# A change to a kernel

A Trainium2 kernel in raw Bass. Each change is traced through the code before it is run; then its result is given, and at the end why.

## The inputs

From the reference program:

~~~python
D_MODEL = 2048
BATCH = 1
SEQ = 256
DEPTH = 1
N_META = 16
CONV_CH = D_MODEL
CONV_WIDTH = 31
GLA_HEADS = 4
GLA_DK = D_MODEL // 2 // GLA_HEADS
GLA_DV = D_MODEL // GLA_HEADS
GLA_GATE_RANK = 16
GLA_TAU = 16.0
GLA_CHUNK = 64
PEER_HEADS = 8
PEER_NKEYS = 128
PEER_N = PEER_NKEYS * PEER_NKEYS
PEER_DK = 256
PEER_TOPK = 16
PEER_TOKEN_BLOCK = 128
EPS = 1e-6
COL_CONV = 2 * CONV_CH
COL_Q = GLA_HEADS * GLA_DK
COL_K = GLA_HEADS * GLA_DK
COL_V = GLA_HEADS * GLA_DV
COL_R = GLA_HEADS * GLA_DV
COL_A = GLA_GATE_RANK
COL_MERGE = 2 * D_MODEL
COL_TOTAL = COL_CONV + COL_Q + COL_K + COL_V + COL_R + COL_A + COL_MERGE
N_MEM = 256
N_MIXERS = 2
EXPAND = 2
INNER = EXPAND * D_MODEL
XA_HEADS = 4
XA_WIDTH = INNER // 4
XA_DIM = XA_WIDTH // XA_HEADS
MIX_WIDTH = INNER - XA_WIDTH
DN_HEAD_DIM = 128
DN_V_HEADS = MIX_WIDTH // DN_HEAD_DIM
DN_QK_HEADS = DN_V_HEADS // 2
DN_QK_WIDTH = DN_QK_HEADS * DN_HEAD_DIM
DN_CONV = 4
DN_CHUNK = 64
SB_HEAD_DIM = 128
SB_BLOCK = 128
def setup_inputs(seed=0):
    out = dict(first_inputs(seed))
    for name, value in second_inputs(seed + 1).items():
        if name != "x":
            out[name + "_2"] = value
    return out
def setup_inputs(seed=0):
    import zlib
    import numpy as np
    out = dict(_drawn_inputs(seed))
    spreads = {}
    factors = {'conv_ln_g': 2.966,
     'conv_ln_b': 3.087,
     'gla_norm_g': 3.449,
     'norm_g_2': 3.802,
     'mem_norm_g_2': 8.0,
     'xa_q_norm_g_2': 8.0,
     'xa_k_norm_g_2': 8.0,
     'dn_out_norm_g_2': 6.136}
    for name, (base, spread) in spreads.items():
        noise = np.random.default_rng([zlib.crc32(name.encode()), seed]).standard_normal(out[name].shape)
        drawn = base * np.exp(spread * noise) if base else spread * noise
        out[name] = __import__('jax').numpy.asarray(drawn.astype(out[name].dtype))
    for name, factor in factors.items():
        out[name] = (out[name] * factor).astype(out[name].dtype)
    return out
~~~

## The kernel

This version passes the check below. Parts that the changes do not touch are left out, as marked.

~~~python
import itertools
import math
from contextlib import ExitStack, contextmanager
import concourse.bass as bass
from concourse import mybir
F32 = mybir.dt.float32
U32 = mybir.dt.uint32
ALU = mybir.AluOpType
ACT = mybir.ActivationFunctionType
AX = mybir.AxisListType
ds = bass.ds
P = 128
D = 2048
KT = D // P
TX = 256
NM = 16
T = NM + TX
MT = TX // P
EPS = 1e-6
PW = 256
RING = 4
TPP = PW // P
BANKS = 8
BANK = 512
# ... lines 25 to 27 left out
GH, GDK, GDV, GRANK = 4, 256, 512, 16
# ... lines 29 to 32 left out
C_A = C_R + GH * GDV
C_MERGE = C_A + GRANK
QKT = GH * GDK // P
GC = 128
GTAU = 16.0
GSUB = 16
PH, NKEY, PTOP = 8, 128, 16
# ... lines 40 to 44 left out
CQKV = 2 * KH * DH + VH * DH
C_AB = CQKV
C_XQ = CQKV + 2 * VH
# ... lines 48 to 51 left out
INNER = 2 * D
# ... lines 53 to 56 left out
                     ("gla_norm_g", 16), ("norm2_g", 16)):
    PAR[_name] = (0, _at, _rows)
    _at += _rows
_at = 0
for _name, _rows in (("mem_norm_g_2", 16), ("norm_g_2", 16), ("xa_q_norm_g_2", 2), ("xa_k_norm_g_2", 2),
# ... lines 62 to 67 stand in the diff
    def sem(name):
        handle = nc.alloc_semaphore(name=name)
        scopes[-1].append(handle)
        return handle
    @contextmanager
    def phase():
        with ExitStack() as c:
            scopes.append([])
# ... lines 76 to 85 left out
    with outer:
        def tensor(name, shape, dt=F32):
            return outer.enter_context(nc.sbuf_tensor(name, shape, dt))
        PS = outer.enter_context(nc.psum_tensor("PS", [P, BANKS, BANK], F32))
        ring = tensor("ring", [P, RING, KT, PW])
# ... lines 91 to 103 left out
        slot_loaded = [sem(f"slot_loaded{s}") for s in range(RING)]
        tile_ready = sem("tile_ready")
        def load_turn(sp, source, i, g0):
            for s in range(RING):
                sp.wait_ge(tile_ready, TPP * (g0 + s + 1) + i * TPI)
                sp.dma_start(ring[:, s, :, :], source(s, i)).then_inc(slot_loaded[s], 16)
        def panels(w, first):
            return lambda s, i: w[first + s + i * RING]
        wout_panel, wq_panel = panels(a["w_out"], 0), panels(a["peer_wq"], 0)
        G_WO, G_WQ, G_DN = 0, 8, 16
        WQ_END = TPI + TPP * G_DN
        def spot(at, *shape):
            return shaped(mem[:, at:at + math.prod(shape)], shape)
        def ring_spot(at, *shape):
# ... lines 118 to 135 stand in the diff
        rT, bT, S = spot(16896, KT, TX), spot(20992, NT, T), spot(23168, NT, GDV)
        kd, qe, qs = spot(27264, NT, GC), spot(28288, NT, GC), spot(29312, NT, GC)
        kdt, vt, o_tok = spot(30336, NT, P), spot(31360, GH, GDV), spot(33408, GH, GDV)
        ref, dec = spot(35456, NT, NSUB), spot(35520, NT, 1)
        ssn, rsn = spot(35528, GH), spot(35532, 2, GH)
        h_tok, mem_tok = spot(0, MT, D), spot(16640, MT, D)
        keyT, grow = spot(31488, 2 * PH, P), spot(33536, D)
        x_in, m_in, k_in, g_in = (sem(n) for n in ("x_in", "mem_in", "keys_in", "norm2_in"))
        xtok, sq, cw = spot(16896, MT, D), spot(4096, D), spot(7168, CONV_W * KT)
        metaT, metaQ, scale_of = spot(20992, KT, NM), spot(21248, KT, NM), spot(21504, T)
        by_row, meta_sum = spot(21776, MT, P), spot(22032, NM)
        gate, hp, acc = spot(16896, 4, T), spot(17984, 4, HPAD + T), spot(19128, 4, TX)
        sums, ls, sqb = spot(20152, 2, TX), spot(23168, NT, T), spot(23168, KT, TX)
        wa2, wal = mem[0:GRANK, 31360:32384], spot(32384, KT, GRANK)
        alT, keep = mem[0:GRANK, 32640:32640 + T], spot(32912, T)
        kdm, ss = spot(33408, NT, NM), spot(35540, 3, MT)
        gm, prod = spot(30336, 4, TX), spot(20992, 4, TX)
        TRI = NT // 2 * GSUB * NSUB * (NSUB + 1) // 2
        ks_f = [ring_spot(10240 + half * TRI, TRI) for half in range(2)]
        attS, vm = ring_spot(10240 + 2 * TRI, GH, GC), ring_spot(10752 + 2 * TRI, KT, NM)
        caus, stat = ring_spot(11008 + 2 * TRI, GC), ring_spot(11136 + 2 * TRI, 2, TX)
        assert 11136 + 2 * TRI + 2 * TX <= 4 * 4096
        mu, rstd = stat[:, 0, :], stat[:, 1, :]
        def ks(half, sub):
            w = (sub + 1) * GSUB
# ... lines 161 to 166 stand in the diff
            (meta_in, x0_in, x1_in, xt_in, par_in, tap_in, wal_in, id_done, consts, masks, sq_done, sq_dve, rt_done, rs_done,
             by_row_ready, meta_sums, rows_done, scale_ready, xs_done, tile_fin,
# ... lines 169 to 175 stand in the diff
                "z_ready", "z_out", "lg", "z_chain", "b_ready", "diffs", "exps", "muls", "kq_out", "v_out", "r_out",
# ... lines 177 to 183 stand in the diff
                def _(sp):
                    sp.dma_start(metaT, a["meta_turned"]).then_inc(meta_in, 16)
                    sp.dma_start(par[:, :, :], a["params"][:, 0:2, :]).then_inc(par_in, 16)
                    sp.dma_start(xtok[:, 0, :], a["x"][0, 0:P, :]).then_inc(x0_in, 16)
                    sp.dma_start(xtok[:, 1, :], a["x"][0, P:2 * P, :]).then_inc(x1_in, 16)
                    sp.dma_start(xT, a["tokens_turned"]).then_inc(xt_in, 16)
# ... lines 190 to 203 stand in the diff
                            for m in range(MT):
                                sp.dma_start(mem_tok[:, m, :], a["mem_2"][0, m * P:(m + 1) * P, :]).then_inc(m_in, 16)
# ... lines 206 to 212 stand in the diff
                def _(pool):
                    nc.gpsimd.memset(ones[:, :], 1.0).then_inc(id_done, 1)
                    nc.gpsimd.memset(eps_c[:, :], EPS).then_inc(id_done, 1)
                    pool.wait_ge(id_done, 2)
                    nc.gpsimd.affine_select(out=ident[:, :], in_=ones[:, :], compare_op=ALU.is_equal, fill=0.0,
# ... lines 218 to 224 left out
                    nc.gpsimd.memset(keep[:, NM:T].rearrange("p (c n) -> p c n", n=GC)[:, :, 0:1], 0.0).then_inc(consts, 1)
# ... lines 226 to 228 left out
                    for k in range(KT):
                        pool.wait_ge(taps_done, conv_done(k))
                        if k == 0:
                            nc.gpsimd.tensor_copy(sums[:, 0, :], conv_y[:, 0, :]).then_inc(lsum, 1)
                        else:
                            pool.wait_ge(lsum, k)
                            nc.gpsimd.tensor_tensor(sums[:, 0, :], sums[:, 0, :], conv_y[:, k, :], ALU.add).then_inc(lsum, 1)
                    pool.wait_ge(squared, 1)
                    for k in range(1, KT):
                        if k > 1:
# ... lines 239 to 244 stand in the diff
                    def bank_free(n):
                        kind, t = first[n]
                        if kind == "a":
                            pe.wait_ge(glu, t + 1)
                        elif kind == "b":
                            pe.wait_ge(gate_ready, t + 1)
                        elif kind == "k":
                            pe.wait_ge(kq_out, t + 1)
                        elif kind == "q":
                            pe.wait_ge(kq_out, NT + t + 1)
                        elif kind == "v":
                            pe.wait_ge(v_out, 2 * t + 2)
                        elif kind == "r":
                            pe.wait_ge(r_out, t + 1)
                        elif kind == "m":
                            pe.wait_ge(m_out, t + 1)
                        elif kind == "y":
                            pe.wait_ge(y_out, t + 1)
                        elif kind == "g":
                            pe.wait_ge(m_out, KT + t + 1)
                        else:
                            pe.wait_ge(o_mul, t + 1)
                    def stream(upto):
                        for n in range(at[0], upto):
                            kind, t = first[n]
                            pe.wait_ge(ft_in[slot_of[n]], 16 * (nth_in[n] + 1))
                            if n >= 4:
                                bank_free(n - 4)
                            if t == 0 and kind == "y":
                                pe.wait_ge(conv_act, KT)
                            if t == 0 and kind == "o":
                                pe.wait_ge(ot_out, MT * KT)
                            wide = kind in "abkv"
                            for k in range(KT):
                                if n == 0:
                                    pe.wait_ge(xs_done, k + 1)
                                if wide:
                                    x = xT[:, k, :]
                                elif kind == "y":
                                    x = conv_y[:, k, :]
                                elif kind == "o":
# ... lines 286 to 295 stand in the diff
                            last = nc.tensor.matmul(PS[0:GRANK, 0, 0:T], wal[:, k, :], xT[:, k, :], start=(k == 0),
                                                    stop=(k == KT - 1))
                        last.then_inc(al_ready, 1)
                    def decays(half):
# ... lines 300 to 303 left out
                        for t in range(4 * half, 4 * half + 4):
                            nc.tensor.matmul(PS[:, t % 4, 0:T], wa2[:, t * P:(t + 1) * P], alT, start=True,
# ... lines 306 to 326 left out
                    def state_products(n, half, L):
                        if half == 0:
                            pe.wait_ge(vt_out, n + 1)
                            pe.wait_ge(kt_out, n + 1)
                            if n:
                                pe.wait_ge(o_out, GH)
# ... lines 333 to 336 left out
                        last.then_inc(s_done, 1)
# ... lines 338 to 349 left out
                    def outputs(n):
# ... lines 351 to 354 left out
                        else:
                            pe.wait_ge(ot_out, KT)
# ... lines 357 to 360 left out
                        last.then_inc(o_done, 1)
                    def out_transposes(n):
                        pe.wait_ge(o_out, GH * (n + 1))
# ... lines 364 to 368 left out
                        last.then_inc(ot_done, 1)
# ... lines 370 to 372 left out
                    nc.tensor.matmul(PS[:, 0, 0:NM], ones[:, :], meta_sum, start=True, stop=True).then_inc(meta_sums, 1)
# ... lines 374 to 385 left out
                    pe.wait_ge(z_out, NT)
# ... lines 387 to 412 left out
                    stream(76)
                    state_products(1, 1, GC)
                    stream(77)
                    v_transposes(2, lambda e: vT[:, e, GC:2 * GC], GC)
                    stream(78)
                    scores(1, 0)
                    stream(79)
                    scores(1, 1)
                    stream(82)
                    out_transposes(0)
                    stream(84)
# ... lines 424 to 430 stand in the diff
                    def evict_to(upto):
                        for n in range(at[0], upto):
                            kind, t = first[n]
                            src = PS[:, 4 + n % 4, :]
                            if kind not in "yo":
                                act.wait_ge(tile_fin, n + 1)
                            if kind == "k":
                                nc.scalar.activation(kq[:, t, :], src[:, 0:T], ACT.Copy).then_inc(kq_out, 1)
                            elif kind == "q":
                                nc.scalar.activation(kq[:, NT + t, NM:T], src[:, 0:TX], ACT.Copy).then_inc(kq_out, 1)
                            elif kind == "v":
                                nc.scalar.activation(vm[:, t, :], src[:, 0:NM], ACT.Copy).then_inc(v_out, 1)
# ... lines 443 to 460 stand in the diff
                        act.wait_ge(kt_done, n + 1)
                        nc.scalar.activation(kdt[0:L, :, :], PS[0:L, 0:2, :].rearrange("p b (t n) -> p (b t) n", n=P),
                                             ACT.Copy).then_inc(kt_out, 1)
                    def vt_evict(n, L):
                        act.wait_ge(vt_done, n + 1)
                        nc.scalar.activation(vt[0:L, :, :], PS[0:L, 0:4, :], ACT.Copy).then_inc(vt_out, 1)
                    def o_norm(n):
                        act.wait_ge(o_done, n + 1)
                        if n:
                            act.wait_ge(ot_done, n)
                        for h in range(GH):
                            nc.scalar.activation(o_tok[:, h, :], PS[:, h, :], ACT.Square, accum_out=ssn[:, h:h + 1]).then_inc(o_squares, 1)
                        act.wait_ge(o_squares, GH * (n + 1))
                        nc.scalar.activation(rsn[:, 0, :], ssn, ACT.Sqrt, bias=eps_c[:, :], scale=1.0 / GDV).then_inc(o_roots, 1)
                    def o_evict(n):
                        act.wait_ge(o_inv, n + 1)
                        for h in range(GH):
                            nc.scalar.activation(o_tok[:, h, :], PS[:, h, :], ACT.Copy, scale=rsn[:, 1, h:h + 1]).then_inc(o_out, 1)
# ... lines 479 to 481 left out
                    nc.scalar.activation(scale_of[:, 0:NM], PS[:, 0, 0:NM], ACT.Sqrt, bias=eps_c[:, :], scale=1.0 / D).then_inc(rt_done, 1)
# ... lines 483 to 486 left out
                    nc.scalar.activation(ss[:, 1, :], ss[:, 0, :], ACT.Sqrt, bias=eps_c[:, :], scale=1.0 / D).then_inc(rt_done, 1)
                    act.wait_ge(rows_done, 1)
                    nc.scalar.activation(scale_of[:, NM:T], PS[:, 1, 0:TX], ACT.Copy).then_inc(scale_ready, 1)
                    for j in range(KT):
                        act.wait_ge(tile_fin, 2 * j + 2)
                        if j >= 4:
                            act.wait_ge(glu, j - 3)
                        nc.scalar.activation(gate[:, j % 4, :], PS[:, 4 + (2 * j + 1) % 4, 0:T], ACT.Sigmoid).then_inc(gate_ready, 1)
                    act.wait_ge(al_ready, 1)
                    nc.scalar.activation(alT, PS[0:GRANK, 0, 0:T], ACT.Copy).then_inc(al_out, 1)
# ... lines 497 to 503 left out
                    act.wait_ge(z_out, NT)
# ... lines 505 to 520 left out
                    nc.scalar.activation(sqb, conv_y, ACT.Square).then_inc(squared, 1)
                    evict_to(52)
                    act.wait_ge(var_done, 1)
                    nc.scalar.activation(rstd, PS[:, 1, 0:TX], ACT.Sqrt, bias=eps_c[:, :], scale=1.0 / D).then_inc(root, 1)
                    evict_to(54)
                    act.wait_ge(normed, 1)
                    for k in range(KT):
                        nc.scalar.activation(conv_y[:, k, :], conv_y[:, k, :], ACT.Silu, bias=pcol("conv_ln_b", k),
                                             scale=pcol("conv_ln_g", k)).then_inc(conv_act, 1)
# ... lines 530 to 536 left out
                    act.wait_ge(s_done, 2)
# ... lines 538 to 540 left out
                    evict_to(74)
# ... lines 542 to 546 left out
                    fade(ks_f[1], ks_f[1], exps)
                    fade(qe, bT[:, :, NM + GC:T], exps)
                    evict_to(77)
                    act.wait_ge(s_done, 4)
                    vt_evict(2, GC)
# ... lines 552 to 558 stand in the diff
                    def evict_to(upto):
                        for n in range(at[0], upto):
                            kind, t = first[n]
                            src = PS[:, 4 + n % 4, 0:TX]
                            if kind == "y":
# ... lines 564 to 578 stand in the diff
                            dve.wait_ge(taps_done, conv_done(j - 4))
                        nc.vector.tensor_tensor(hp[:, j % 4, HPAD:], PS[:, 4 + 2 * j % 4, 0:T], gate[:, j % 4, :],
                                                ALU.mult).then_inc(glu, 1)
                    def chunk_diffs(n):
                        t0 = NM + n * GC
# ... lines 584 to 587 left out
                        dve.wait_ge(zchain, 2 + NT + n)
                        for sub in range(NSUB):
                            w = (sub + 1) * GSUB
                            r = ref[:, :, sub:sub + 1]
                            for half in range(2):
                                tt = slice(NT // 2 * half, NT // 2 * (half + 1))
                                nc.vector.tensor_tensor(ks(half, sub), r[:, tt, :].broadcast_to([P, NT // 2, w]), b[:, tt, 0:w],
                                                        ALU.subtract).then_inc(diffs, 1)
# ... lines 596 to 609 left out
                    def mask(n, half):
# ... lines 611 to 613 left out
                        if n and half == 0:
                            dve.wait_ge(o_done, 1)
                        for sub in range(NSUB):
                            w = (sub + 1) * GSUB
                            cols = slice(sub * GSUB, w)
# ... lines 619 to 622 left out
                    def o_inverse(n):
                        dve.wait_ge(o_roots, n + 1)
                        nc.vector.reciprocal(rsn[:, 1, :], rsn[:, 0, :]).then_inc(o_inv, 1)
                    def state(n, half):
                        dve.wait_ge(s_done, 2 * n + half + 1)
# ... lines 628 to 634 left out
                    def out_evict(n):
                        dve.wait_ge(ot_done, n + 1)
                        if n == 0:
                            dve.wait_ge(r_out, KT)
                        for e in range(KT):
                            cols = slice(n * GC, (n + 1) * GC)
                            nc.vector.scalar_tensor_tensor(oT[:, e, cols], PS[:, e // 4, (e % 4) * P:(e % 4 + 1) * P],
                                                           pcol("gla_norm_g", e), rT[:, e, cols], ALU.mult, ALU.mult).then_inc(ot_out, 1)
# ... lines 643 to 645 left out
                    nc.vector.tensor_reduce(meta_sum, metaQ.rearrange("p k n -> p n k"), axis=AX.X, op=ALU.add).then_inc(sq_dve, 1)
# ... lines 647 to 651 left out
                    nc.vector.reciprocal(scale_of[:, 0:NM], scale_of[:, 0:NM]).then_inc(rs_done, 1)
# ... lines 653 to 662 left out
                    for k in range(KT):
                        nc.vector.scalar_tensor_tensor(xT[:, k, :], xT[:, k, :], pcol("norm1_g", k), scale_of, ALU.mult,
                                                       ALU.mult).then_inc(xs_done, 1)
# ... lines 666 to 672 left out
                    for g in range(KT // 2):
                        dve.wait_ge(glu, 2 * g + 2)
                        for tap in range(CONV_W):
                            for j in (2 * g, 2 * g + 1):
                                src = hp[:, j % 4, tap:tap + TX]
# ... lines 678 to 691 left out
                    nc.vector.scalar_tensor_tensor(bT, bT, 0.0, ls, ALU.min, ALU.subtract).then_inc(zchain, 1)
                    dve.wait_ge(zchain, 1)
                    for t in range(NT):
                        nc.vector.tensor_tensor_scan(bT[:, t, :], keep, bT[:, t, :], 0.0, ALU.mult, ALU.add).then_inc(zchain, 1)
                    dve.wait_ge(zchain, 1 + NT)
                    nc.vector.tensor_tensor(kdm, bT[:, :, NM - 1:NM].broadcast_to([P, NT, NM]), bT[:, :, 0:NM],
                                            ALU.subtract).then_inc(diffs, 1)
                    nc.vector.tensor_tensor(kd, bT[:, :, NM + GC - 1:NM + GC].broadcast_to([P, NT, GC]), bT[:, :, NM:NM + GC],
                                            ALU.subtract).then_inc(diffs, 1)
                    chunk_diffs(0)
                    dve.wait_ge(mean_done, 1)
                    nc.vector.tensor_scalar(mu, PS[:, 0, 0:TX], 1.0 / D, None, ALU.mult).then_inc(mu_ready, 1)
                    dve.wait_ge(mu_ready, 1)
                    nc.vector.tensor_tensor(conv_y, conv_y, mu.unsqueeze(1).broadcast_to([P, KT, TX]), ALU.subtract).then_inc(centred, 1)
                    dve.wait_ge(exps, 7)
                    dve.wait_ge(kq_out, 2 * NT)
                    nc.vector.tensor_tensor(kdm, kdm, kq[:, 0:NT, 0:NM], ALU.mult).then_inc(muls, 1)
                    nc.vector.tensor_tensor(kd, kd, kq[:, 0:NT, NM:NM + GC], ALU.mult).then_inc(muls, 1)
# ... lines 710 to 717 left out
                    nc.vector.tensor_tensor(conv_y, conv_y, rstd.unsqueeze(1).broadcast_to([P, KT, TX]), ALU.mult).then_inc(normed, 1)
# ... lines 719 to 734 left out
                    mask(1, 1)
                    evict_to(82)
                    out_evict(0)
                    evict_to(84)
# ... lines 739 to 745 stand in the diff
        CG, GU, KU, UT, BANKS_U, PG, PB = D - CD, D - CU, CU // P, 4, 4, 4, 3
        W0, W1 = ring_spot(0, NKEY // LO, P, LO), spot(4096, NKEY // LO, P, LO)
        weights_of = (W0, W1)
        Ug = spot(20736, US, GU)
# ... lines 750 to 753 left out
        sq_tok, memT = spot(20736, MT, D), spot(4096, KT, TX)
# ... lines 755 to 761 left out
        NKV, KVB, MPS = 8, (3, 5), KU // 2
# ... lines 763 to 769 left out
        first, second = spot(34560, OS, NKEY), spot(34560 + OS * NKEY, OS, NKEY)
# ... lines 771 to 778 left out
        kx_dram = nc.dram_tensor("memory_keys", (P, XH * XD // P, TX), F32).ap()
        vx_dram = nc.dram_tensor("memory_values", (P, MT, XH * XD), F32).ap()
        mem_dram = nc.dram_tensor("memory_turned", (P, KT, TX), F32).ap()
        pick_dram = nc.dram_tensor("second_keys", (MT, P, P), F32).ap()
        kx_in, vx_in = sem("memory_keys_in"), sem("memory_values_in")
# ... lines 784 to 805 left out
        wt_in = [sem(f"wt_in{s}") for s in range(WS)]
        ab_in = sem("wab_in")
# ... lines 808 to 836 left out
        with phase() as c:
            (f_in, h_added, h_squares, ht_done, ht_out, m_squares, m_roots,
# ... lines 839 to 844 left out
             nt_out, pool_step, dve_step, pe_step) = (sem("p_" + n) for n in (
# ... lines 846 to 858 left out
            u_in = [sem(f"u_in{s}") for s in range(US)]
            vg_in = [sem(f"vg_in{s}") for s in range(GS)]
# ... lines 861 to 864 left out
            with nc.Block() as block:
                @block.sync
                def _(sp):
# ... lines 868 to 892 left out
                    def kv_out(p):
                        sp.wait_ge(kv_taken, 2 * (p + 1))
                        to = kx_dram[:, 2 * p:2 * p + 2, :] if p < NKV // 2 else vx_dram[:, :, (p - NKV // 2) * PW:(p - NKV // 2 + 1) * PW]
# ... lines 896 to 981 left out
                def _(pe):
# ... lines 983 to 1113 left out
                    def dense(i, m):
# ... lines 1115 to 1118 left out
                        for at in range(0, CD, BANK):
                            w = min(BANK, CD - at)
                            to = PS[:, 2 * m + at // BANK, :] if w == BANK else PS[:, 4 + m, 0:w]
# ... lines 1122 to 1328 left out
                def _(dve):
# ... lines 1330 to 1352 left out
                    def search(n):
                        m, h = divmod(n, PH)
                        src = score_t(n).rearrange("p (s k) -> p s k", s=2)
# ... lines 1356 to 1561 left out
        tiles = [("x", 48 + t, 48 + t) for t in range(8)]
# ... lines 1563 to 1576 left out
        before = [{kind: sum(1 for x in tiles[:n] if x[0] == kind) for kind in "xcz"} for n in range(NTILE + 1)]
# ... lines 1578 to 1634 left out
        def pair(x):
            return x.unsqueeze(2).broadcast_to([P, QG, VG // QG, P])
# ... lines 1637 to 1647 left out
        with phase() as c:
# ... lines 1649 to 1663 left out
            with nc.Block() as block:
# ... lines 1665 to 1729 left out
                def _(pe):
# ... lines 1731 to 1822 left out
                    for i in range(NG):
# ... lines 1824 to 1837 left out
                        for l in range(LEV):
                            for m in range(MT):
# ... lines 1840 to 1844 left out
                                for h in range(VG):
                                    to = PS[:, m, h * P:(h + 1) * P]
# ... lines 1847 to 1918 left out
                    ks = [list(range(KT)), [k for k in range(KT) if k not in late] + late]
# ... lines 1920 to 2108 left out
                def _(dve):
                    at = [0]
                    def evict(n):
                        kind, wt, dst = tiles[n]
                        had = before[n][kind]
                        if kind == "c":
                            src, to = bank_of(n), dacc[:, had % 4, :]
# ... lines 2116 to 2194 left out
                    for i in range(NG):
# ... lines 2196 to 2199 left out
                        else:
                            dve.wait_ge(o_done, 2 * i)
                        rows = decay[:, i % 2, :, :]
                        dve.wait_ge(decay_in[i % 2], 16 * (i // 2 + 1))
                        for m in range(MT):
                            nc.vector.tensor_tensor(dT[:, m, :, :], rows[:, :, m * P:(m + 1) * P], cast4(colg(0, m, i)),
                                                    ALU.subtract).then_inc(d_ready, 1)
                            dve.wait_ge(d_ready, i * 5 + (2 * m + 1))
                            nc.vector.scalar_tensor_tensor(dT[:, m, :, :], dT[:, m, :, :], 0.0,
                                                           mneg.unsqueeze(1).broadcast_to([P, VG, P]), ALU.min,
                                                           ALU.add).then_inc(d_ready, 1)
                        nc.vector.tensor_tensor(kdl[:, :, :], rows[:, :, P - 1:P], colg(0, 0, i), ALU.subtract).then_inc(d_ready, 1)
# ... lines 2212 to 2224 left out
                        for m in range(MT):
                            dve.wait_ge(p_done, i * (LEV * MT) + (m + 1))
                            nc.vector.tensor_tensor(YT[:, m, :, :], idb, No[:, m, :, :], ALU.subtract).then_inc(fixed, 1)
                            dve.wait_ge(p_out, i * (LEV * MT) + (m + 1))
                            nc.vector.tensor_tensor(Y[:, m, :, :], idb, Pb[:, m, :, :], ALU.subtract).then_inc(y_out, 1)
# ... lines 2230 to 2238 left out
                        for l in range(1, LEV):
                            for m in range(MT):
# ... lines 2241 to 2247 left out
                                ins.then_inc(y_out, 1)
# ... lines 2249 to 2261 left out
                        nc.vector.tensor_tensor(vt[:, 1, :, :], vt[:, 1, :, :], u[:, 1, :, :], ALU.subtract).then_inc(r_ready, 1)
# ... lines 2263 to 2270 left out
                    for i in range(4):
                        for cg in range(2):
                            for m in range(MT):
                                dve.wait_ge(tile_ready, WQ_END + i * TPI + 4 * cg + 2 + m + 1)
                                xc = x1[:, m, i * 2 * PW + cg * PW:i * 2 * PW + (cg + 1) * PW]
                                nc.vector.tensor_tensor(xc, xc, PS[:, cg * MT + m, 0:PW], ALU.add).then_inc(o2_taken, 1)
# ... lines 2277 to 2281 left out
def kernel(**inputs):
# ... lines 2283 to 2297 left out
    given["peer_keys"] = np.concatenate([given.pop(name)[0].transpose(2, 0, 1) for name in ("peer_k1", "peer_k2")], axis=1)
    dn, w2 = given.pop("dn_w_in_2")[0], given.pop("w_out_2")[0]
    peer_v = given.pop("peer_v")[0]
    w_in, w_co, w_go = (given.pop(name)[0] for name in ("w_in", "w_conv_out", "w_gla_out"))
# ... lines 2302 to 2310 stand in the diff
    for name, (t, at, rows) in PAR.items():
        par[:, t, at:at + rows] = (given[name] if name == "norm2_g" else given.pop(name)).reshape(rows, P).T
    given["params"] = par
    given["conv_taps"] = given.pop("conv_w")[0].reshape(CONV_W * KT, P).T
    given["dn_taps"] = given.pop("dn_conv_w_2")[0].reshape(-1, P).T
# ... lines 2316 to 2319 left out
    wide = np.concatenate([dn[:, 0:CQKV], dn[:, C_XQ:]], axis=1)
    given["dn_tiles"] = wide.reshape(KT, P, -1, P).transpose(2, 1, 0, 3)
# ... lines 2322 to 2333 left out
~~~

## The check

Each version is built for the chip and then run in the instruction-level simulator with its race detector on. The run must end, and the outputs must be finite and agree with the reference within bounds. A version can fail by a data race, a semaphore race, a deadlock, NaN or inf, wrong values, a read of memory that it has not written, or a refusal by the build. The simulator fills memory that was never written with NaN and refuses most reads of bytes that still belong to an earlier tile.

## Change 1, to the kernel above

~~~diff
--- before.py
+++ after.py
@@ -62,6 +62,14 @@
                      ("dn_out_norm_g_2", 1)):
     PAR[_name] = (1, _at, _rows)
     _at += _rows
+def first_order():
+    tiles = [x for j in range(KT) for x in (("a", j), ("b", j))]
+    tiles += [("k", t) for t in range(QKT)] + [("q", t) for t in range(QKT)]
+    tiles += [("v", t) for t in range(KT)] + [("r", t) for t in range(KT)]
+    tiles += [x for t in range(4) for x in (("m", t), ("y", t))]
+    tiles += [(kind, t + j) for t in range(4, KT, 2) for kind in "my" for j in range(2)]
+    tiles += [(kind, t + j) for t in range(0, KT, 2) for kind in "go" for j in range(2)]
+    return tiles
 def build(nc, a, out):
     outer = ExitStack()
     scopes = [[]]
@@ -118,18 +126,22 @@
             return shaped(ring_f[:, at:at + math.prod(shape)], shape)
         ring_f = ring[:, :, :, :].rearrange("p s k n -> p (s k n)")
         NT, NSUB = 2 * GH, GC // GSUB
-        FS = 5
-        first = [x for j in range(KT) for x in (("a", j), ("b", j))]
-        first += [("k", t) for t in range(NT)] + [("q", t) for t in range(NT)]
-        first += [("v", t) for t in range(KT)] + [("r", t) for t in range(KT)]
-        first += [x for t in range(KT) for x in (("m", t), ("y", t))]
-        first += [x for t in range(KT) for x in (("g", t), ("o", t))]
+        FS = 6
+        first = first_order()
         NF = len(first)
-        LATE = NF - 9
-        slot_of = [n % FS if n < LATE else 2 + (n - LATE) % 3 for n in range(NF)]
+        N0, KH2 = 88, KT // 2
+        NPAIRS = (NF - N0) // 2
+        LATE = NF - 8
+        slot_of = [n % 5 if n < N0 else (3 + n - N0) % FS if n < LATE else (3, 4, 5, 2)[(n - LATE) % 4] for n in range(NF)]
         nth_in = [slot_of[:n].count(slot_of[n]) for n in range(NF)]
         last_in = [max([j for j in range(n) if slot_of[j] == slot_of[n]], default=-1) for n in range(NF)]
-        wslot = ring_spot(0, FS, KT, P)
+        FREE01 = max(n for n in range(NF) if slot_of[n] < 2) + 1
+        wslots = [ring_spot(2048 * s if s < 5 else 13312, KT, P) for s in range(FS)]
+        tsum = ring_spot(10240, 3, KH2, P)
+        pair_out = ring_spot(15360, 2, 4, P)
+        pair_u = [spot(20736 + 512 * s, 4, P) for s in range(2)]
+        sum_x = [spot(23168 + 1024 * i, KH2, P) for i in range(4)]
+        sum_y = [spot(at, KH2, P) for at in (27264, 28288, 22016, 29312)]
         conv_y, oT, xT = spot(0, KT, TX), spot(4096, KT, TX), spot(8192, KT, T)
         vT, mixT = oT, spot(12544, KT, TX)
         kq = spot(12544, 2 * NT, T)
@@ -161,6 +173,12 @@
             at = NT // 2 * GSUB * sub * (sub + 1) // 2
             return ks_f[half][:, at:at + NT // 2 * w].rearrange("p (t n) -> p t n", n=w)
         TAPS = 2 * CONV_W
+        Y_END = first.index(("y", KT - 1)) + 1
+        def quarter(kind, m, k):
+            ks = slice(k * KH2, (k + 1) * KH2)
+            if kind in "mg":
+                return xT[:, ks, NM + m * P:NM + (m + 1) * P]
+            return (conv_y if kind == "y" else oT)[:, ks, m * P:(m + 1) * P]
         def conv_done(j):
             return TAPS * (j // 2) + TAPS - 1 + j % 2
         with phase() as c:
@@ -169,7 +187,7 @@
              gate_ready, glu, taps_done, pad_done, al_ready, al_out, z_ready, z_out, lg, zchain, b_ready, diffs, exps, muls,
              kq_out, v_out, r_out, m_out, y_out, o_mul, o_add, lsum, mean_done, mu_ready, centred, squared, qsum, var_done,
              root, rstd_ready, normed, conv_act, kt_done, kt_out, vt_done, vt_out, s_done, s_out, att_done, att_out, o_done,
-             o_squares, o_roots, o_inv, o_out, ot_done, ot_out) = (sem("f_" + n) for n in (
+             o_squares, o_roots, o_inv, o_out, ot_done, ot_out, s_made, t_made, product_fin, first_out, paired) = (sem("f_" + n) for n in (
                 "meta_in", "x0_in", "x1_in", "xT_in", "par_in", "tap_in", "wal_in", "id_done", "consts", "masks", "sq_done", "sq_dve",
                 "rt_done", "rs_done", "by_row", "meta_sums", "rows_done", "scale_ready", "xT_scaled",
                 "tile_fin", "gate_ready", "glu", "taps_done", "pad_done", "al_ready", "al_out",
@@ -177,7 +195,7 @@
                 "m_out", "y_out", "o_mul", "o_add", "lsum", "mean_done", "mu_ready", "centred", "squared", "qsum", "var_done", "root",
                 "rstd_ready", "conv_normed", "conv_act", "k_transposed", "kdt_out", "v_transposed", "vt_out", "state_done",
                 "state_out", "att_done", "att_out", "go_done", "go_squares", "go_roots", "go_inverse", "go_out",
-                "o_transposed", "oT_out"))
+                "o_transposed", "oT_out", "operand_sums", "weight_sums", "product_fin", "first_product_out", "paired"))
             ft_in = [sem(f"ft_in{s}") for s in range(FS)]
             with nc.Block() as block:
                 @block.sync
@@ -190,14 +208,16 @@
                     for n in range(NF):
                         if last_in[n] >= 0:
                             sp.wait_ge(tile_fin, last_in[n] + 1)
-                        sp.dma_start(wslot[:, slot_of[n], :, :], a["first_tiles"][n]).then_inc(ft_in[slot_of[n]], 16)
+                        if slot_of[n] == 5 and nth_in[n] == 0:
+                            sp.wait_ge(o_done, 2)
+                        sp.dma_start(wslots[slot_of[n]], a["first_tiles"][n]).then_inc(ft_in[slot_of[n]], 16)
                         if n == 1:
                             sp.dma_start(cw, a["conv_taps"]).then_inc(tap_in, 16)
                             sp.dma_start(dcw[:, :], a["dn_taps"]).then_inc(tap_in, 16)
                             sp.dma_start(wal, a["w_alow"]).then_inc(wal_in, 16)
                             sp.dma_start(wa2, a["w_alpha2"][0]).then_inc(wal_in, 16)
-                        if n == LATE - 3:
-                            sp.wait_ge(tile_fin, first.index(("y", KT - 1)) + 1)
+                        if n == NF - 12:
+                            sp.wait_ge(tile_fin, Y_END)
                             for m in range(MT):
                                 sp.dma_start(h_tok[:, m, :], a["x"][0, m * P:(m + 1) * P, :]).then_inc(x_in, 16)
                             sp.wait_ge(ot_out, MT * KT)
@@ -206,7 +226,9 @@
                             sp.dma_start(keyT, a["peer_keys"]).then_inc(k_in, 16)
                             sp.dma_start(grow, a["norm2_g"][0:1, :].broadcast_to([P, D])).then_inc(g_in, 16)
                     for s in range(RING):
-                        sp.wait_ge(tile_fin, LATE - 3 if s == 0 else NF)
+                        sp.wait_ge(tile_fin, FREE01 if s == 0 else NF)
+                        if s == RING - 1:
+                            sp.wait_ge(o_add, KT)
                         sp.dma_start(ring[:, s, :, :], wout_panel(s, 0)).then_inc(slot_loaded[s], 16)
                     sp.wait_ge(tap_in, 32)
                 @block.gpsimd
@@ -239,6 +261,21 @@
                             pool.wait_ge(qsum, k - 1)
                         nc.gpsimd.tensor_tensor(sums[:, 1, :], sqb[:, 0, :] if k == 1 else sums[:, 1, :], sqb[:, k, :],
                                                 ALU.add).then_inc(qsum, 1)
+                    def operand_sums(i, kind, s):
+                        nc.gpsimd.tensor_tensor(s[0], quarter(kind, 1, 0), quarter(kind, 1, 1), ALU.add).then_inc(s_made, 1)
+                        nc.gpsimd.tensor_tensor(s[2], quarter(kind, 0, 0), quarter(kind, 1, 0), ALU.subtract).then_inc(s_made, 1)
+                        pool.wait_ge(s_made, 4 * i + 1)
+                        nc.gpsimd.tensor_tensor(s[1], s[0], quarter(kind, 0, 0), ALU.subtract).then_inc(s_made, 1)
+                        pool.wait_ge(s_made, 4 * i + 3)
+                        nc.gpsimd.tensor_tensor(s[3], quarter(kind, 0, 1), s[1], ALU.subtract).then_inc(s_made, 1)
+                    pool.wait_ge(o_done, 2)
+                    pool.wait_ge(xs_done, KT)
+                    operand_sums(0, "m", sum_x)
+                    pool.wait_ge(conv_act, KT)
+                    operand_sums(1, "y", sum_y)
+                    pool.wait_ge(tile_fin, Y_END)
+                    pool.wait_ge(ot_out, MT * KT)
+                    operand_sums(2, "o", sum_y)
                 @block.tensor
                 def _(pe):
                     at = [0]
@@ -286,10 +323,40 @@
                                     x = oT[:, k, :]
                                 else:
                                     x = xT[:, k, NM:T]
-                                last = nc.tensor.matmul(PS[:, 4 + n % 4, 0:T if wide else TX], wslot[:, slot_of[n], k, :], x,
+                                last = nc.tensor.matmul(PS[:, 4 + n % 4, 0:T if wide else TX], wslots[slot_of[n]][:, k, :], x,
                                                         start=(k == 0), stop=(k == KT - 1))
                             last.then_inc(tile_fin, 1)
                         at[0] = upto
+                    def product(bank, at, w, x):
+                        for k in range(KH2):
+                            last = nc.tensor.matmul(PS[:, bank, at * P:(at + 1) * P], w[:, k, :], x[:, k, :], start=(k == 0),
+                                                    stop=(k == KH2 - 1))
+                        return last
+                    def pair(q):
+                        n = N0 + 2 * q
+                        kind, t = first[n]
+                        b0, b1 = 2 * (q % 4), 2 * (q % 4) + 1
+                        wa, wb = wslots[slot_of[n]], wslots[slot_of[n + 1]]
+                        s = sum_x if kind in "mg" else sum_y
+                        pe.wait_ge(ft_in[slot_of[n]], 16 * (nth_in[n] + 1))
+                        if q >= 4:
+                            pe.wait_ge(paired, 4 * (q - 3))
+                        elif q == 0:
+                            pe.wait_ge(ot_out, MT * KT)
+                        elif q >= 2:
+                            bank_free(N0 - 8 + 2 * q)
+                            bank_free(N0 - 7 + 2 * q)
+                        product(b0, 0, wa[:, 0:KH2, :], quarter(kind, 0, 0))
+                        pe.wait_ge(t_made, 4 * q + 2)
+                        pe.wait_ge(s_made, 4 if kind in "mg" else 8 if kind == "y" else 12)
+                        product(b0, 2, wb[:, 0:KH2, :], s[2])
+                        product(b0, 3, tsum[:, 0, :, :], s[0]).then_inc(product_fin, 1)
+                        pe.wait_ge(t_made, 4 * q + 3)
+                        product(b0, 1, tsum[:, 1, :, :], s[1]).then_inc(product_fin, 1)
+                        pe.wait_ge(t_made, 4 * q + 4)
+                        product(b1, 1, tsum[:, 2, :, :], quarter(kind, 1, 1)).then_inc(product_fin, 1)
+                        product(b1, 0, wa[:, KH2:KT, :], quarter(kind, 0, 1)).then_inc(tile_fin, 1)
+                        product(b1, 2, wb[:, KH2:KT, :], s[3]).then_inc(tile_fin, 1)
                     def low_rank():
                         pe.wait_ge(wal_in, 32)
                         for k in range(KT):
@@ -424,7 +491,9 @@
                     outputs(1)
                     stream(86)
                     out_transposes(1)
-                    stream(NF)
+                    stream(N0)
+                    for q in range(NPAIRS):
+                        pair(q)
                 @block.scalar
                 def _(act):
                     at = [2 * KT]
@@ -443,18 +512,22 @@
                                 nc.scalar.activation(vT[:, t, :], src[:, NM:T], ACT.Copy).then_inc(v_out, 1)
                             elif kind == "r":
                                 nc.scalar.activation(rT[:, t, :], src[:, 0:TX], ACT.Silu).then_inc(r_out, 1)
-                            elif kind in "mg":
-                                if kind == "m":
-                                    if t == 0:
-                                        act.wait_ge(s_done, 4)
-                                    elif t >= 4:
-                                        act.wait_ge(y_out, t - 3)
-                                elif t < 4:
-                                    act.wait_ge(y_out, KT - 3 + t)
-                                else:
-                                    act.wait_ge(o_mul, t - 3)
+                            elif kind == "m":
+                                if t == 0:
+                                    act.wait_ge(s_done, 4)
                                 nc.scalar.activation(gm[:, t % 4, :], src[:, 0:TX], ACT.Sigmoid).then_inc(m_out, 1)
                         at[0] = max(upto, at[0])
+                    def pair_gate(q):
+                        kind, t = first[N0 + 2 * q]
+                        act.wait_ge(paired, 4 * (q + 1))
+                        if kind == "m":
+                            act.wait_ge(y_out, t - 2)
+                        elif t < 4:
+                            act.wait_ge(y_out, KT - 2 + t)
+                        else:
+                            act.wait_ge(o_mul, t - 2)
+                        nc.scalar.activation(gm[:, t % 4:t % 4 + 2, :], pair_out[:, 0, :, :].rearrange("p (a b) n -> p a (b n)", b=MT),
+                                             ACT.Sigmoid).then_inc(m_out, 2)
                     def fade(x, src, by):
                         nc.scalar.activation(x, src, ACT.Exp, scale=1.0 / GTAU).then_inc(by, 1)
                     def kt_evict(n, L):
@@ -552,7 +625,14 @@
                     evict_to(84)
                     o_norm(1)
                     o_evict(1)
-                    evict_to(NF)
+                    evict_to(N0)
+                    for q in range(NPAIRS):
+                        act.wait_ge(product_fin, 3 * q + 2)
+                        if q >= 2:
+                            act.wait_ge(paired, 4 * (q - 1))
+                        nc.scalar.activation(pair_u[q % 2][:, 0, :], PS[:, 2 * (q % 4), 0:P], ACT.Copy).then_inc(first_out, 1)
+                        if q % 2 == 0:
+                            pair_gate(q)
                 @block.vector
                 def _(dve):
                     at = [0]
@@ -564,15 +644,53 @@
                                 dve.wait_ge(tile_fin, n + 1)
                                 dve.wait_ge(m_out, t + 1)
                                 nc.vector.tensor_tensor(mixT[:, t, :], src, gm[:, t % 4, :], ALU.mult).then_inc(y_out, 1)
-                            elif kind == "o":
-                                dve.wait_ge(tile_fin, n + 1)
-                                dve.wait_ge(m_out, KT + t + 1)
-                                if t >= 4:
-                                    dve.wait_ge(o_add, t - 3)
-                                nc.vector.tensor_tensor(prod[:, t % 4, :], src, gm[:, t % 4, :], ALU.mult).then_inc(o_mul, 1)
-                                dve.wait_ge(o_mul, t + 1)
-                                nc.vector.tensor_tensor(mixT[:, t, :], mixT[:, t, :], prod[:, t % 4, :], ALU.add).then_inc(o_add, 1)
                         at[0] = max(upto, at[0])
+                    def weight_sums(q):
+                        n = N0 + 2 * q
+                        wa, wb = wslots[slot_of[n]], wslots[slot_of[n + 1]]
+                        dve.wait_ge(ft_in[slot_of[n]], 16 * (nth_in[n] + 1))
+                        dve.wait_ge(ft_in[slot_of[n + 1]], 16 * (nth_in[n + 1] + 1))
+                        if q:
+                            dve.wait_ge(product_fin, 3 * q - 2)
+                        nc.vector.tensor_tensor(tsum[:, 0, :, :], wb[:, 0:KH2, :], wa[:, 0:KH2, :], ALU.subtract).then_inc(t_made, 1)
+                        nc.vector.tensor_tensor(wb[:, 0:KH2, :], wb[:, KH2:KT, :], wb[:, 0:KH2, :], ALU.subtract).then_inc(t_made, 1)
+                        if q:
+                            dve.wait_ge(product_fin, 3 * q - 1)
+                        dve.wait_ge(t_made, 4 * q + 1)
+                        nc.vector.tensor_tensor(tsum[:, 1, :, :], wb[:, KH2:KT, :], tsum[:, 0, :, :], ALU.subtract).then_inc(t_made, 1)
+                        if q:
+                            dve.wait_ge(product_fin, 3 * q)
+                        dve.wait_ge(t_made, 4 * q + 3)
+                        nc.vector.tensor_tensor(tsum[:, 2, :, :], wa[:, KH2:KT, :], tsum[:, 1, :, :], ALU.subtract).then_inc(t_made, 1)
+                    def pair_evict(q):
+                        n = N0 + 2 * q
+                        kind, t = first[n]
+                        x = PS[:, 2 * (q % 4), :].rearrange("p (i n) -> p i n", n=P)
+                        y = PS[:, 2 * (q % 4) + 1, :].rearrange("p (i n) -> p i n", n=P)
+                        to, u = pair_out[:, q % 2, :, :], pair_u[q % 2]
+                        dve.wait_ge(tile_fin, n + 2)
+                        if kind == "m" and t > 4 or kind == "g":
+                            dve.wait_ge(m_out, t if kind == "m" else KT + t)
+                        dve.wait_ge(first_out, q + 1)
+                        nc.vector.tensor_tensor(u[:, 3, :], x[:, 1, :], u[:, 0, :], ALU.add).then_inc(paired, 1)
+                        dve.wait_ge(paired, 4 * q + 1)
+                        nc.vector.tensor_tensor(u[:, 1:3, :], x[:, 2:4, :], u[:, 3:4, :].broadcast_to([P, 2, P]), ALU.add).then_inc(paired, 1)
+                        dve.wait_ge(paired, 4 * q + 2)
+                        nc.vector.tensor_tensor(to[:, 0:3, :], y[:, 0:3, :], u[:, 0:3, :], ALU.add).then_inc(paired, 1)
+                        nc.vector.tensor_tensor(to[:, 3, :], x[:, 3, :], u[:, 1, :], ALU.add).then_inc(paired, 1)
+                    def pair_mix(q):
+                        kind, t = first[N0 + 2 * q]
+                        to = pair_out[:, q % 2, :, :].rearrange("p (a b) n -> p a (b n)", b=MT)
+                        mix, by = mixT[:, t:t + 2, :], gm[:, t % 4:t % 4 + 2, :]
+                        dve.wait_ge(paired, 4 * (q + 1))
+                        if kind == "y":
+                            dve.wait_ge(m_out, t + 2)
+                            nc.vector.tensor_tensor(mix, to, by, ALU.mult).then_inc(y_out, 2)
+                        else:
+                            dve.wait_ge(m_out, KT + t + 2)
+                            nc.vector.tensor_tensor(to, to, by, ALU.mult).then_inc(o_mul, 2)
+                            dve.wait_ge(o_mul, t + 2)
+                            nc.vector.tensor_tensor(mix, mix, to, ALU.add).then_inc(o_add, 2)
                     def gated(j):
                         dve.wait_ge(gate_ready, j + 1)
                         if j >= 4:
@@ -739,7 +857,14 @@
                     o_inverse(1)
                     evict_to(86)
                     out_evict(1)
-                    evict_to(NF)
+                    weight_sums(0)
+                    evict_to(N0)
+                    for q in range(NPAIRS):
+                        if q + 1 < NPAIRS:
+                            weight_sums(q + 1)
+                        pair_evict(q)
+                        if q % 2:
+                            pair_mix(q)
         def flat(t):
             return t.rearrange("p k n -> p (k n)")
         HN, US, GS, VS, OS, LO = MT * PH, 4, 4, 4, 4, 16
@@ -2302,9 +2427,10 @@
     cols = [w_in[:, at + j * P:at + (j + 1) * P] for j in range(KT) for at in (0, D)]
     cols += [w_in[:, at + j * P:at + (j + 1) * P] for at in (C_K, C_Q) for j in range(GH * GDK // P)]
     cols += [w_in[:, at + j * P:at + (j + 1) * P] for at in (C_V, C_R) for j in range(KT)]
-    for at, w in ((C_MERGE, w_co), (C_MERGE + D, w_go)):
-        for j in range(KT):
-            cols += [w_in[:, at + j * P:at + (j + 1) * P], w[:, j * P:(j + 1) * P]]
+    at_of = {"m": (w_in, C_MERGE), "g": (w_in, C_MERGE + D), "y": (w_co, 0), "o": (w_go, 0)}
+    for kind, j in first_order()[len(cols):]:
+        w, at = at_of[kind]
+        cols.append(w[:, at + j * P:at + (j + 1) * P])
     given["first_tiles"] = np.stack([x.reshape(KT, P, P).transpose(1, 0, 2) for x in cols])
     given["w_alow"] = w_in[:, C_A:C_MERGE].reshape(KT, P, GRANK).transpose(1, 0, 2)
     par = np.zeros((P, 2, P), np.float32)
~~~

### Trace

1. Hunks in order.
- `first_order()` makes the tile list: m/y alternate for t<4, then in twos (m m y y), then g g o o.
- Slots: `FS = 6`, `N0 = 88`, `LATE = NF - 8`, new `wslots`, `tsum`, `pair_out`, `pair_u`, `sum_x`, `sum_y`.
- `quarter`, `Y_END`; five new semaphores in the tuple.
- SP: slot 5 waits `o_done`; the `x_in` point moves to `NF - 12`; ring refill waits `FREE01`, then `o_add`.
- Pool: `operand_sums` three times.
- PE: `product`, `pair`. ACT: `pair_gate`, copy of the first product. DVE: `weight_sums`, `pair_evict`, `pair_mix`.
- Host: columns follow `first_order()`.

2. Indices. 32 a/b + 16 k/q + 32 v/r + 8 = 88 = N0. Six groups of 4 reach 112, eight reach 144 = NF, so `NPAIRS` = 28 and `Y_END` = 112. Even q is m or g, odd q is y or o. On the host `cols` holds 80 entries when the loop starts, and `first_order()[80:]` begins with m0, y0. The weights match the tiles.

3. Is the algebra right? Let X(m,k) be the quarters, B11/B21 the halves of `wa`, B12/B22 those of `wb`. s[0]=X10+X11, s[1]=s[0]-X00, s[2]=X00-X10, s[3]=X01-s[1]. tsum0=B12-B11, `wb` low becomes B22-B12, tsum1=B22-tsum0, tsum2=B21-tsum1. Bank b0 holds P1=X00·B11, P6=s1·tsum1, P7=s2·(B22-B12), P5=s0·tsum0. Bank b1 holds P2=X01·B21, -P4=X11·tsum2, P3=s3·B22. Eviction: u3=P1+P6, u1=u3+P7, u2=u3+P5; outputs P1+P2, u1-P4, u2+P3, u1+P5. These are Winograd's C11, C21, C12, C22. With `(a b) n -> a (b n)`, a is the feature tile and b the token half. Correct.

4. Addresses, in fp32 elements. TRI=4·16·36=2304, so ks_f covers 10240..14848, attS to 15360, vm to 15616, caus to 15744, stat to 16256. tsum is 10240..13312, slot 5 13312..15360, pair_out 15360..16384. Does slot 5 land on live attS? Its first load is n=90, behind `sp.wait_ge(o_done, 2)`, after `outputs(1)`. tsum is first written after `out_evict(1)`, whose `ot_done` 2 follows scores and outputs on PE. caus and stat were read by DVE earlier in its queue, at the latest in `mask(1, 1)`, whose `att_out` that `ot_done` 2 also follows.

5. Memory side. pair_u is 20736..21760: the tail of rT and part of bT. ACT first writes it after `product_fin` 2, which needs PE's `ot_out` 32, so rT is consumed. mem_tok ends exactly at 20736. sum_x covers S (23168..27264). sum_y covers kd, qe, 22016..23040 of bT, and qs. Pool waits `o_done` 2 before writing any; the state, decay and score readers precede that output. sum_y ends at 30336, where gm begins, and keyT starts at 31488, beyond gm's end 31360.

6. Slots. n=87 uses 2, n=88 uses 3, n=89 uses 4, n=90 uses 5, n=91 uses 0. n=135 uses 2; 136..143 use 3,4,5,2,3,4,5,2. n=139 reuses slot 2 after 135. `FREE01` = 135: n=134 is slot 1 as `wa` of pair 23, and its count 135 fires after `product(b1, 0, wa[...])`, the last reader; slot 0 was n=133. Ring quarter 0 (0..4096) is then free. Quarter 3 holds pair_out and waits `o_add` 16, reached by eight increments of 2.

7. Can DVE overwrite a sum still read? weight_sums(1): `product_fin` 1 releases tsum0 (P5), 2 releases tsum1 (P6), 3 releases tsum2 (P4). Middle q=12: 34, 35, 36, the counts of pair 11. q=27: 79, 80, 81. PE needs t_made 4q+2, 4q+3, 4q+4, and the edit of `wb` is covered by the first. Op 2 overwrites what op 1 reads, both on DVE with no wait between them. `tsum1` reads tsum0 behind t_made 4q+1, `tsum2` behind 4q+3.

8. PSUM banks. q=0,1 use 0..3 after `ot_out` 32. q=2 uses 4,5 after bank_free(84), (85); q=3 uses 6,7 after (86), (87). q=4 waits paired 4. ACT reads b0 only after product_fin 3q+2, and P6 is the last write to b0; PE goes on in b1. DVE waits `tile_fin` n+2 and `first_out`, so no two engines meet in one bank. Does `start` clear an earlier product? The Trainium skill's PSUM page says only bits are cleared, not data, and every group is closed before the next starts. Each DVE op has one PSUM input; Pool touches none.

9. gm and pair_out. m4 waits y_out 2, m6 waits 4, m8 waits 6. g0 waits 14 (y12, y13), g2 waits 16, g4 waits o_mul 2. pair_out[0] is rewritten at m6 behind m_out 6 and at g0 behind m_out 16. The half for odd q is read and written only by DVE, with waits on `paired` between. pair_u[q%2] waits paired 4(q-1), which is the whole of pair q-2. mixT 0:2 read at o0 follows y_out 14 through m_out 18.

10. Deadlock? DVE runs weight_sums(0) before evict_to(88): loads 88, 89 wait tile_fin 84, 85, and PE reaches 88 needing only y_out 2 from DVE, already given. In iteration q, weight_sums(q+1) needs pair q's products; PE pair q needs paired 4(q-3), earlier. Load n=139 waits tile_fin 136, pair 23. ACT gate(q) needs paired 4(q+1), which needs first_out q+1, issued just before. No cycle.

11. Inputs overwritten: h_tok (0..4096) overlays conv_y after tile_fin 112, past the y products; Pool's y sums finished before s_made 8. Its "o" sums overwrite sum_y also after 112, and PE waits s_made 12. The wait on `ot_out` removed with stream's o tiles is replaced by the one at q=0.

12. What is left: compute increments of 2, where the Trainium skill's overview says compute semaphores go by 1, though nothing says a 2 is refused; and added rounding ahead of top-k selection, in fp32 and small. The riskiest new access is the refill of slot 5 and tsum over the attention scratch, closed by `sp.wait_ge(o_done, 2)` and `ot_done`. No fault was found, so the forecast is a pass.

Verdict before the run: it passes the check (chance of passing: 83 in 100).

### Result

The version passed the check. It also gave the right result on a Trainium2 chip.

## Why change 1 passed

A near version failed with a data race:

~~~text
RaceCondition: Single-core race (core 0)
WRITE(ring) without proper synchronization with prior op READ(ring) which is Activation instruction #194, but this WRITE is only synchronized with Activation instructions through #192. The current op is SDMA packets on HWDGE queue of SP (qSPDynamicHW) engines 0,1,2,3,4,5,6,7,8,9,10,11,12,13,14,15 (#162 on engine 0).
Prior Instruction I-4538 : ACT Activation out=[dt.float32@mem_set+30848:[[35584, 128], [1, 512]]] in=[dt.float32@ring_set+15360:[[16384, 128], [1, 512]], 0, 1, 0] func=ActivationFunctionType.Sigmoid  update:S[f_m_out]+=2
[cut]
~~~

From that version to this one:

~~~diff
--- before.py
+++ after.py
@@ -228,4 +228,6 @@
                     for s in range(RING):
                         sp.wait_ge(tile_fin, FREE01 if s == 0 else NF)
+                        if s == RING - 1:
+                            sp.wait_ge(o_add, KT)
                         sp.dma_start(ring[:, s, :, :], wout_panel(s, 0)).then_inc(slot_loaded[s], 16)
                     sp.wait_ge(tap_in, 32)
~~~

The easiest place to break is the refill of the ring. `pair_out = ring_spot(15360, 2, 4, P)` occupies 15360..16384, inside quarter 3 (12288..16384), where `sp.dma_start(ring[:, s, :, :], ...)` writes `w_out`. `tile_fin` at NF = 144 proves that PE has finished, but not that the last `pair_gate` and `pair_mix` have. ACT's `pair_gate` and DVE's `pair_mix` still read `pair_out` afterwards.

`sp.wait_ge(o_add, KT)` closes this. The last `pair_mix` (t = 14) waits `m_out` KT + 16 = 32, which the last gate raises. It then waits `o_mul` 16 and brings `o_add` to 16 through eight increments of 2. So the value 16 orders both readers ahead of the DMA.

Without that line the checker stopped on this pair: the message names the SP queue's WRITE(ring) against Activation #194, a Sigmoid reading `ring_set+15360`, 512 wide, with `f_m_out` += 2. Its output at 30848 is `gm[:, 2:4, :]` (30336 + 2·256), which fits t = 14, so likely the gate of pair 26. The near version differs only by the two lines with `o_add`. The deciding rule, that a DMA write needs proper synchronization with every earlier compute reader of the bytes it overwrites, comes from the message and the code's addresses.

Quarter 2 holds only `tsum` and weight slots, and `tile_fin` NF covers those.

The trace in hindsight. The forecast was right. Step 6 decided it: it places `pair_out` in quarter 3 and names the wait for `o_add` 16. Step 12 ranked slot 5 and `tsum` as riskiest instead.

Step 11 is false in "The wait on `ot_out` removed with stream's o tiles": `if t == 0 and kind == "o"` still stands in `stream`, but is not reached, since `stream(N0)` ends before entry 88. The wait that now acts is `pe.wait_ge(ot_out, MT * KT)` at q = 0, as the step says.

Step 1 is false in "the `x_in` point moves to `NF - 12`": the old `LATE - 3`, with `LATE = NF - 9`, was already `NF - 12`, so only its spelling changes. The other numbers recount correctly. The result settles step 12's doubts: increments of 2 are accepted, although the Trainium skill's overview says compute semaphores go by 1, and the reordered fp32 sums stay within the bounds. The chip run also gave the right result.

To carry over. When a change puts scratch for ACT or DVE into a buffer that a later DMA refills, list every engine that reads the scratch and check that the refill waits on a count reached after the last of them, since PE's own completion count does not cover evictions that PE has not waited for.
